# A change to a kernel

A Trainium2 kernel in raw Bass. Each change is traced through the code before it is run; then its result is given, and at the end why.

## The inputs

From the reference program:

~~~python
D_MODEL = 1024
BATCH = 1
SEQ = 256
DEPTH = 1
CHUNK = 64
Q_BLOCK = 128
ATT_HEADS = 8
ATT_HEAD_DIM = 64
ATT_WIDTH = ATT_HEADS * ATT_HEAD_DIM
IDX_HEADS = 8
IDX_DIM = 64
TOPK_MAX = 256
REL_BUCKETS = 32
REL_MAX_DIST = 1024
CONV_CH = 512
CONV_WIDTH = 31
N_BRANCH = 2
PEER_HEADS = 8
N_KEYS = 128
N_EXPERTS = N_KEYS * N_KEYS
PEER_QDIM = 256
PEER_HALF = PEER_QDIM // 2
PEER_TOPK = 16
PEER_TOKEN_BLOCK = 128
PLE_DIM = 256
EPS = 1e-6
IN_WIDTHS = (ATT_WIDTH, ATT_WIDTH, ATT_WIDTH, IDX_HEADS * IDX_DIM, IDX_DIM, IDX_HEADS, 2 * CONV_CH, N_BRANCH * D_MODEL)
IN_TOTAL = 3 * ATT_WIDTH + IDX_HEADS * IDX_DIM + IDX_DIM + IDX_HEADS + 2 * CONV_CH + N_BRANCH * D_MODEL
CTX_LEN = 256
GRID_W = 64
D_MIX = D_MODEL
D_CONV = D_MIX // 2
D_RWKV = D_MIX - D_CONV
RWKV_HEAD = 64
RWKV_HEADS = D_RWKV // RWKV_HEAD
W_LORA = 64
A_LORA = 64
G_LORA = 128
N_DIR = 2
D_FF = ((8 * D_MODEL // 3 + 127) // 128) * 128
PROJ = 3 * D_CONV + 3 * D_RWKV + W_LORA + A_LORA + G_LORA
def setup_inputs(seed=0):
    out = dict(first_inputs(seed))
    for name, value in second_inputs(seed + 1).items():
        if name != "x":
            out[name + "_2"] = value
    return out
def setup_inputs(seed=0):
    import zlib
    import numpy as np
    out = dict(_drawn_inputs(seed))
    spreads = {}
    factors = {'rel_bias': 3.026,
     'b_gate': 5.868,
     'q_norm_g': 3.935,
     'k_norm_g': 4.287,
     'conv_ln_b': 3.869,
     'ple_norm_g': 6.212,
     'ctx_2': 8.0,
     'c_ctx_2': 8.0,
     'ada_b_2': 4.541,
     'rw_w0_2': 3.631,
     'rw_w_up_2': 8.0,
     'rw_a0_2': 2.868,
     'rw_k_k_2': 24.172,
     'rw_k_a_2': 8.0,
     'rw_ln_g_2': 5.931,
     'rw_ln_b_2': 64.0,
     'ffn_conv_b_2': 40.77,
     'norm2_g_2': 3.113}
    for name, (base, spread) in spreads.items():
        noise = np.random.default_rng([zlib.crc32(name.encode()), seed]).standard_normal(out[name].shape)
        drawn = base * np.exp(spread * noise) if base else spread * noise
        out[name] = __import__('jax').numpy.asarray(drawn.astype(out[name].dtype))
    for name, factor in factors.items():
        out[name] = (out[name] * factor).astype(out[name].dtype)
    return out
~~~

## The kernel

This version passes the check below. Parts that the changes do not touch are left out, as marked.

~~~python
from contextlib import ExitStack
import math
import numpy as np
import concourse.bass as bass
from concourse import mybir
F32 = mybir.dt.float32
U32 = mybir.dt.uint32
ALU = mybir.AluOpType
ACT = mybir.ActivationFunctionType
AX_X = mybir.AxisListType.X
P = 128
T = 256
TB = T // P
D = 1024
DC = D // P
# ... lines 16 to 23 left out
PH, NK, PK = 8, 128, 16
NSEL = PH * PK
QUARTERS = 4
HEADS = PH // QUARTERS
# ... lines 28 to 41 left out
RING = 8
GROUP = 2
# ... lines 44 to 131 left out
    tile("ctx_k", part(w, 0, DC, K20, 512))
# ... lines 133 to 150 left out
def build(nc, dram, out_dram):
# ... lines 152 to 154 left out
    tile_at = {name: i for i, (name, _, _) in enumerate(tiles)}
    with ExitStack() as ctx:
        sems = {}
        def S(name):
            if name not in sems:
                sems[name] = ctx.enter_context(nc.semaphore(name))
            return sems[name]
        def whole(handle, shape):
            return handle[tuple(slice(0, n) for n in shape)]
        def sb(name, shape, dt=F32):
            return whole(ctx.enter_context(nc.sbuf_tensor(name, shape, dt)), shape)
# ... lines 166 to 181 left out
        actT = sb("actT", [P, DC, T])
        normed = sb("normed", [P, TB, D])
        stat = sb("stat", [P, 80])
# ... lines 185 to 189 left out
        def K(name, p=P):
            at, n = KC[name]
            return const[0:p, at:at + n]
# ... lines 193 to 195 left out
        PS = whole(ctx.enter_context(nc.psum_tensor("psum", [P, 8, 512], F32)), [P, 8, 512])
        G = [PS[:, 2 * i:2 * i + 2, :].rearrange("p i n -> p (i n)") for i in range(2)]
        AUX = PS[:, 4:8, :]
# ... lines 199 to 247 left out
        dots, gelu, acts = [r.take(RING).rearrange("p (g n) -> p g n", n=GROUP) for _ in range(3)]
# ... lines 249 to 258 left out
        qpT = chunks(16)
# ... lines 260 to 262 left out
        keysT = r.take(2 * PH * NK).rearrange("p (g n) -> p g n", g=2 * PH)
        gbc = r.take(D)
        r = rest
        sc = [r.take(2 * PH * NK).rearrange("p (g n) -> p g n", g=2 * PH) for _ in range(TB)]
# ... lines 267 to 279 left out
        spread_e, spread_g = [r.take(HEADS * PK * QUADS) for _ in range(2)]
# ... lines 281 to 286 left out
        def scan_memory(full, r, free, beside=None):
# ... lines 288 to 345 left out
        ctx_m.tiles, ctx_m.wide, ctx_m.roots = ("ctx_k", "ctx_lora", "ctx_v"), G, G[0]
# ... lines 347 to 374 left out
        for i, (_, _, parts) in enumerate(tiles):
            n_parts[i % WSLOTS] += len(parts)
            landed_at.append(16 * n_parts[i % WSLOTS])
        def sp_weights(sp):
            for i, (name, width, parts) in enumerate(tiles):
# ... lines 380 to 390 left out
                if i >= WSLOTS:
                    sp.wait_ge(S("tile_done"), i - WSLOTS + 1)
# ... lines 393 to 397 left out
        def pe_tile(pe, name, buffer=True):
            i = tile_at[name]
            _, width, parts = tiles[i]
            pe.wait_ge(S(f"landed{i % WSLOTS}"), landed_at[i])
            if buffer and i >= 2:
                pe.wait_ge(S(f"freed{i % 2}"), i // 2)
            kc = parts[0][1]
            return ring[:, i % WSLOTS, 0:kc * width].rearrange("p (k n) -> p k n", n=width), G[i % 2]
        def pe_features(pe, name, act, n_chunks=4):
            w, out = pe_tile(pe, name)
            kc = w.shape[1]
            for c in range(n_chunks):
                for k in range(kc):
                    mm = nc.tensor.matmul(out[:, c * T:(c + 1) * T], w[:, k, c * P:(c + 1) * P], act[:, k, :],
                                          start=(k == 0), stop=(k == kc - 1))
            mm.then_inc(S("tile_done"), 1)
        def pe_tokens(pe, name, act):
# ... lines 415 to 420 left out
            mm.then_inc(S("tile_done"), 1)
        def product(eng, name, chunks=4):
            i = tile_at[name]
            eng.wait_ge(S("tile_done"), i + 1)
            return G[i % 2]
        def freed(name):
            return S(f"freed{tile_at[name] % 2}")
        def feat(ps, n=4):
            return ps[:, 0:n * T].rearrange("p (c t) -> p c t", c=n)
# ... lines 430 to 441 left out
        def act_norm(act, tag, src, dst, col, ready=(), gain=False):
            blocks = TB if tag == "n6" else 1
            for b in range(blocks):
                for name, v in ready:
                    act.wait_ge(S(name), v if blocks == 1 else b + 1)
                nc.scalar.activation(dst[:, b, :], src[:, b, :], ACT.Square,
                                     accum_out=stat[:, col + b:col + b + 1]).then_inc(S("norm_squares"), 1)
            act.wait_ge(S("norm_squares"), so_far(tag, TB, TB))
            nc.scalar.activation(stat[:, col + 2:col + 4], stat[:, col:col + 2], ACT.Sqrt, scale=1.0 / D,
                                 bias=K("eps")).then_inc(S("norm_root"), 1)
            if not gain:
                act.wait_ge(S("norm_recip"), so_far(tag, 1, 1))
                nc.scalar.activation(dst[:, 0, :], src[:, 0, :], ACT.Copy,
                                     scale=stat[:, col + 4:col + 5]).then_inc(S("normed_ok"), 1)
        def dve_norm(dve, steps, tag, src, dst, col, gain=None, ready=()):
            if tag != "n6":
                for name, v in ready:
                    dve.wait_ge(S(name), v)
                nc.vector.tensor_tensor_reduce(dst[:, 1, :], src[:, 1, :], src[:, 1, :], 1.0, 0.0, ALU.mult, ALU.add,
                                               stat[:, col + 1:col + 2]).then_inc(S("norm_squares"), 1)
            dve.wait_ge(S("norm_root"), so_far(tag, 1, 1))
            nc.vector.reciprocal(stat[:, col + 4:col + 6], stat[:, col + 2:col + 4]).then_inc(S("norm_recip"), 1)
# ... lines 464 to 509 left out
        def pe_project(pe):
            pe.wait_ge(S("const_in"), 16)
            pe.wait_ge(S("rel_in"), 32)
            nc.tensor.matmul(AUX[0:AH, 0, 0:3 * P], relb, onehot, start=True, stop=True).then_inc(S("rel_pe"), 1)
# ... lines 514 to 529 left out
            mm.then_inc(S("tile_done"), 1)
# ... lines 531 to 604 left out
        def act_first(act):
# ... lines 606 to 609 left out
            nc.scalar.copy(hbias, AUX[0:AH, 0, 0:3 * P]).then_inc(S("rel_cp"), 1)
# ... lines 611 to 614 left out
            nc.scalar.activation(sg, feat(product(act, "glu_g")), ACT.Sigmoid).then_inc(freed("glu_g"), 1)
            for g, name in enumerate(("q", "k")):
                nc.scalar.copy(qk[:, 2 * g:2 * g + 2, :], toks(product(act, name))).then_inc(freed(name), 1)
            act.wait_ge(freed("k"), tile_at["k"] // 2 + 1)
            act.wait_ge(freed("q"), tile_at["q"] // 2 + 1)
            nc.scalar.activation(qksq, qk, ACT.Square).then_inc(S("qk_sq"), 1)
            nc.scalar.copy(vtok, toks(product(act, "v"))).then_inc(freed("v"), 1)
            act.wait_ge(S("toep_pe"), 1)
            nc.scalar.copy(toep, AUX[:, :, :].rearrange("p i (h t) -> p (i h) t", h=2)).then_inc(S("toep_cp"), 1)
            act.wait_ge(S("qk_ss"), 1)
            nc.scalar.activation(qks, qks, ACT.Sqrt, scale=1.0 / HD, bias=K("eps")).then_inc(S("qk_rt"), 1)
            nc.scalar.copy(qiT, feat(product(act, "qi"))).then_inc(freed("qi"), 1)
            out = product(act, "kiwi")
            nc.scalar.copy(kiT, out[:, 0:T])
            nc.scalar.copy(wi, out[:, 512:512 + TB * AH].rearrange("p (b n) -> p b n", b=TB)).then_inc(freed("kiwi"), 1)
            act.wait_ge(freed("kiwi"), tile_at["kiwi"] // 2 + 1)
            act.wait_ge(freed("qi"), tile_at["qi"] // 2 + 1)
# ... lines 632 to 641 left out
            def gates_of(i):
# ... lines 643 to 646 left out
                ins.then_inc(freed(f"gate{i}"), 1)
# ... lines 648 to 650 left out
            nc.scalar.activation(lnr, AUX[:, 1, 0:T], ACT.Sqrt, bias=K("eps")).then_inc(S("cv_rt"), 1)
            nc.scalar.copy(silu_0, silu_c[:, 0, :]).then_inc(S("silu_c"), 1)
# ... lines 653 to 656 left out
            for b in range(TB):
# ... lines 658 to 663 left out
                nc.scalar.copy(prT[:, 0:m, :], AUX[:, 0:m // 4, :].rearrange("p i (h t) -> p (i h) t", t=P)).then_inc(
                    S("pt_cp"), 1)
                act.wait_ge(S("av_pe"), b + 1)
                nc.scalar.copy(attT[:, :, b * P:(b + 1) * P],
                               AUX[:, 0, :].rearrange("p (c t) -> p c t", c=4)).then_inc(S("av_cp"), 1)
        def dve_first(dve, st):
# ... lines 670 to 680 left out
            dve.wait_ge(freed("glu_g"), tile_at["glu_g"] // 2 + 1)
            nc.vector.tensor_tensor(upad[:, :, TAPS - 1:], ps, sg, ALU.mult).then_inc(freed("glu_a"), 1)
            dve.wait_ge(freed("glu_a"), tile_at["glu_a"] // 2 + 1)
# ... lines 684 to 704 left out
            nc.vector.tensor_scalar(kT, AUX[:, 2:4, :].rearrange("p i (c t) -> p (i c) t", t=T), C("k_g"), None,
                                    ALU.mult).then_inc(S("kT_cp"), 1)
            for b in range(TB):
# ... lines 708 to 720 left out
                hide = K("hide").rearrange("p (b t) -> p b t", b=TB)[:, b, 0:n]
# ... lines 722 to 731 left out
            st.link(nc.vector.tensor_tensor(ycv, ycv, AUX[:, 0:1, 0:T].to_broadcast([P, CC, T]), ALU.subtract))
# ... lines 733 to 759 left out
            for i in range(2):
                if i:
                    some(3)
                dve.wait_ge(freed("gate2"), tile_at["gate2"] // 2 + 1)
                dve.wait_ge(freed("gate3"), tile_at["gate3"] // 2 + 1)
                nc.vector.tensor_tensor(mixT[:, 4 * i:4 * i + 4, :], feat(product(dve, f"conv_out{i}")),
                                        gates[:, DC + 4 * i:DC + 4 * i + 4, :], ALU.mult).then_inc(
                                            freed(f"conv_out{i}"), 1)
            for i in range(2):
                some(3)
                nc.vector.tensor_tensor(ysq, feat(product(dve, f"att_out{i}")), gates[:, 4 * i:4 * i + 4, :],
                                        ALU.mult).then_inc(freed(f"att_out{i}"), 1)
                dve.wait_ge(freed(f"att_out{i}"), tile_at[f"att_out{i}"] // 2 + 1)
# ... lines 773 to 779 left out
        def add_product(dve, name, tag):
            for i in range(2):
                dst = xres[:, :, 512 * i:512 * (i + 1)]
                nc.vector.tensor_tensor(dst, toks(product(dve, f"{name}{i}")), dst, ALU.add).then_inc(
                    freed(f"{name}{i}"), 1)
        def wait_freed(eng, name):
            eng.wait_ge(freed(name), tile_at[name] // 2 + 1)
# ... lines 787 to 791 left out
        def pool_first(pool):
# ... lines 793 to 799 left out
            pool.dma_start(keysT, dram["keysT"]).then_inc(S("keys_in"), 16)
# ... lines 801 to 826 left out
        normed_rows = nc.dram_tensor("normed_rows", (T, D), F32, kind="Internal").ap()
        scratch = nc.dram_tensor("bias_rows", (AH, 3 * P), F32, kind="Internal").ap()
        PER_TURN = RING // GROUP
        TURNS = NSEL // RING
        GROUPS = PER_TURN * TURNS
        SUMS = AUX[:, 0:2, :]
        SUM_READS = 3
        assert TURNS * RING == NSEL and RING % QUADS == 0 and GROUP * 2 == QUADS
        def rows_ahead(b, t, g):
            return t * RING + (NSEL * b + g * GROUP)
        def turn_slots(b, t, first=0, count=RING):
            for k in range(first, first + count):
                n = NSEL * b + k
                yield k, n % RING, t * RING + n, t + n // RING + 1
# ... lines 841 to 852 stand in the diff
            n = HEADS * PK
            for j in range(QUADS):
                mm = nc.tensor.matmul(dst[QP * j:QP * (j + 1), :], K("ident_q"), src[:, n * j:n * (j + 1)],
                                      start=True, stop=True)
            mm.then_inc(S(f"spread_{what}"), 1)
        def pe_select(pe, b, quarter):
            for _ in range(SELECT_PIECES - 1):
                yield
            for what in "eg":
                pe_spread(pe, what, QUARTERS * b + quarter, SPREAD[what])
            yield
        def quad_row(b, g):
            if b == 0:
                return (normed, high)[g // 2][:, g % 2, :]
# ... lines 867 to 870 left out
        def pe_quads(pe):
            pe.wait_ge(S("last_tokens"), 16)
            pe.wait_ge(S("ckk_dve"), 3)
            for g in range(QUADS):
                if g >= 2:
                    pe.wait_ge(S("quads_cp"), g - 1)
                for i in range(2):
                    for j in range(QUADS):
                        mm = nc.tensor.matmul(G[g % 2][QP * j:QP * (j + 1), 512 * i:512 * (i + 1)],
                                              K("ident")[:, QP * g:QP * (g + 1)], quad_last[:, 512 * i:512 * (i + 1)],
                                              start=True, stop=True)
                        if i == 1:
                            mm.then_inc(S("quads_pe"), 1)
                yield
        def act_quads(act):
            product(act, "ctx_v")
            for g in range(QUADS):
                act.wait_ge(S("quads_pe"), QUADS * (QUADS if g == QUADS - 1 else g + 1))
                nc.scalar.copy(quad_row(1, g), G[g % 2]).then_inc(S("quads_cp"), 1)
                yield
        def act_quad_tokens(act, half):
            for j in range(QUADS):
                src = normed_rows[0:P].rearrange("(g t) d -> t g d", g=QUADS)
                act.dma_start((normed, high)[half][QP * j:QP * (j + 1), :, :], src[:, 2 * half:2 * half + 2, :]).then_inc(
                    S(f"quad_in{half}"), 16)
        def pe_queries(pe):
# ... lines 897 to 946 stand in the diff
            act.wait_ge(S("gate_sub"), QUARTERS * b + quarter + 1)
            nc.scalar.activation(tsc, tsc, ACT.Exp).then_inc(S("gate_exp"), 1)
            yield
        def dve_queries(dve, st, mod):
            wait_freed(dve, "mix_out0")
            wait_freed(dve, "mix_out1")
            dve.sem_inc(S("dve_mixed"), 1)
            dve.wait_ge(S("gbc_in"), 16)
            dve_norm(dve, st, "n2", xres, normed, 8, gain=gbc)
            copy_turned_plain(dve, "n2")
            for _ in mod:
                pass
            dve.wait_ge(S("ada_used"), 6 * DC)
            st.settle()
# ... lines 961 to 971 left out
        def copy_turned_plain(dve, tag):
            for i in (1, 3):
                dve.wait_ge(S("turn_pe"), so_far(tag, DC // 2, i + 1))
                nc.vector.tensor_copy(actT[:, 2 * i:2 * i + 2, :],
                                      aux[i].rearrange("p (c t) -> p c t", c=2)).then_inc(S("turn_dve"), 1)
        def dve_select(dve, st, b, quarter):
            heads = range(quarter * PH // QUARTERS, (quarter + 1) * PH // QUARTERS)
            n_h = len(heads)
            n_s = 2 * n_h
            scores = sc[b][:, 2 * heads[0]:2 * heads[-1] + 2, :]
            turn = QUARTERS * b + quarter
            dve.wait_ge(S("sc_cp"), TB * quarter + b + 1)
# ... lines 984 to 1004 left out
            for a in range(PK // 2):
                n = PK // (a + 1)
# ... lines 1007 to 1012 left out
            n = PK // 2
            st.run(nc.vector.tensor_tensor(cs[:, :, at:at + n], v[:, :, 0, n:PK],
                                           v[:, :, 1, 0:1].to_broadcast([P, n_h, n]), ALU.add))
            st.run(nc.vector.scalar_tensor_tensor(ci[:, :, at:at + n], ix[:, :, 0, n:PK], float(NK),
# ... lines 1017 to 1036 left out
            nc.vector.tensor_tensor(tsc, tsc, bc(gsum, P, n_h, PK), ALU.subtract).then_inc(S("gate_sub"), 1)
            for h in range(n_h):
                if h:
                    yield
                st.link(nc.vector.tensor_tensor(eq, K("iota").unsqueeze(1).to_broadcast([P, PK, NCAND]),
                                                bc(tposf[:, h, :], P, PK, NCAND), ALU.is_equal))
                st.link(nc.vector.tensor_tensor(eq, eq, ci[:, h:h + 1, :].to_broadcast([P, PK, NCAND]), ALU.mult))
                st.link(nc.vector.tensor_reduce(eif[:, h * PK:(h + 1) * PK], eq, AX_X, ALU.add))
            es = slice(heads[0] * PK, (heads[-1] + 1) * PK)
            n = n_h * PK
            quad = K("quad").unsqueeze(1).to_broadcast([P, n, QUADS])
            nc.vector.tensor_tensor(spread_e.rearrange("p (n g) -> p n g", g=QUADS), bc(eif, P, n, QUADS), quad,
                                    ALU.mult).then_inc(S("spread_e_in"), 1)
            if turn == 0:
                dve.wait_ge(S("spread_e"), 1)
                nc.vector.tensor_copy(eidx[:, b, es], FIRST["e"]).then_inc(S("eidx_ok"), 1)
            yield
            dve.wait_ge(S("gate_exp"), turn + 1)
            st.link(nc.vector.tensor_reduce(gsum, tsc, AX_X, ALU.add))
            st.link(nc.vector.reciprocal(gsum, gsum))
            st.link(nc.vector.tensor_tensor(tsc, tsc, bc(gsum, P, n_h, PK), ALU.mult))
# ... lines 1058 to 1062 left out
            if turn:
                dve.wait_ge(S("spread_e"), turn + 1)
                nc.vector.tensor_copy(eidx[:, b, es], SPREAD["e"]).then_inc(S("eidx_ok"), 1)
            dve.wait_ge(S("spread_g"), turn + 1)
            nc.vector.tensor_copy(gate[:, b, es], (SPREAD if turn else FIRST)["g"]).then_inc(S("gates_done"), 1)
            dve.wait_ge(S("gates_done"), turn + 1)
            yield
        def pool_rows(pool):
            for n in range(TB * NSEL):
                b, i = divmod(n, NSEL)
                if i % (NSEL // QUARTERS) == 0:
                    pool.wait_ge(S("eidx_ok"), QUARTERS * b + i // (NSEL // QUARTERS) + 1)
# ... lines 1075 to 1095 left out
        def act_group(act, b, t, g, count):
            act.wait_ge(S("dots_ok"), t * PER_TURN + (GROUPS * b + g + 1))
            nc.scalar.activation(gelu[:, g, 0:count], dots[:, g, 0:count], ACT.Gelu_apprx_tanh).then_inc(S("gelu_ok"), 1)
            if isinstance(t, int):
                act.wait_ge(S("gates_done"), QUARTERS * b + (t * RING + g * GROUP + count - 1) // (NSEL // QUARTERS) + 1)
            act.wait_ge(S("gelu_ok"), t * PER_TURN + (GROUPS * b + g + 1))
            for j in range(count):
                nc.scalar.activation(acts[:, g, j:j + 1], gelu[:, g, j:j + 1], ACT.Copy,
                                     scale=gate[:, b, bass.ds(t * RING + (g * GROUP + j), 1)]).then_inc(S("acts_ok"), 1)
            for k, pos, n, filled in turn_slots(b, t, g * GROUP, count):
                j = k - g * GROUP
                act.wait_ge(S("acts_ok"), rows_ahead(b, t, g) + j + 1)
                nc.scalar.activation(diag[:, pos, :], K("ident_q"), ACT.Copy,
# ... lines 1109 to 1122 left out
        def groups_of_rows(eng, group, b, first, last):
            while first < last:
                t, g = divmod(first, PER_TURN)
                if g or t == 0 or last - first < 2 * PER_TURN:
                    group(eng, b, t, g, GROUP)
                    first += 1
                else:
                    end = min(last // PER_TURN, TURNS - 1)
                    if group is act_group:
                        eng.wait_ge(S("gates_done"), TB * QUARTERS)
                    with eng.Fori(t, end) as i:
                        for g in range(PER_TURN):
                            group(eng, b, i, g, GROUP)
                    first = PER_TURN * end
        def pe_rows(pe, b, first, last):
            if first == 0:
# ... lines 1139 to 1145 stand in the diff
            half = P // 2
            for dst, src, i in ((slice(0, P), slice(0, P), 0), (slice(0, half), slice(half, P), 1), (slice(half, P), slice(0, half), 1)):
                x = xres[dst, b, 512 * i:512 * (i + 1)]
                nc.vector.tensor_tensor(x, x, SUMS[src, i, :], ALU.add).then_inc(S("sums_read"), 1)
        def act_ple(act):
            act_norm(act, "n3", xres, normed, 16, ready=[("sums_read", SUM_READS * TB)])
            copy_turned(act, "n3", aux, lambda c: C("ple_g", c), None, actT, 0)
            for i in range(2):
                nc.scalar.activation(sgate[:, :, 512 * i:512 * (i + 1)], toks(product(act, f"ple_gate{i}")),
                                     ACT.Sigmoid).then_inc(freed(f"ple_gate{i}"), 1)
        def dve_ple(dve, st):
            dve_norm(dve, st, "n3", xres, normed, 16, ready=[("sums_read", SUM_READS * TB)])
            copy_turned(dve, "n3", aux, lambda c: C("ple_g", c), None, actT, 1)
            for i in range(2):
# ... lines 1160 to 1164 left out
        def pe_ple(pe):
# ... lines 1166 to 1168 left out
            for i in range(2):
                pe_tokens(pe, f"ple_gate{i}", actT)
# ... lines 1171 to 1173 left out
        def act_ple_proj(act):
            for i in range(2):
                nc.scalar.copy(pproj[:, :, 512 * i:512 * (i + 1)], toks(product(act, f"ple_proj{i}"))).then_inc(
                    freed(f"ple_proj{i}"), 1)
                yield
            for g in range(2):
                act.wait_ge(S("gatebc_pe"), g + 1)
                nc.scalar.copy(gatebc[:, g, :], gate_bank(g)).then_inc(S("gatebc_ok"), 1)
                yield
        def pe_ple_proj(pe):
# ... lines 1184 to 1189 left out
            for g, first in enumerate((2 * DC, 5 * DC)):
                wait_freed(pe, f"ple_proj{g}")
                for c in range(DC):
                    mm = nc.tensor.matmul(gate_bank(g)[:, c * P:(c + 1) * P],
                                          modT[:, first + c, 0:1].to_broadcast([P, P]), K("ident"), start=True, stop=True)
                mm.then_inc(S("gatebc_pe"), 1)
                yield
        def gate_bank(g):
            return G[tile_at[f"ple_proj{g}"] % 2]
        NORMS = dict(x1=(0, 0, 0, "norm1_g"), ctx=(1, 0, 1, "norm1_g"), x2=(2, 3 * DC, 0, "norm2_g"))
        def sp_ctx(sp):
            wait_freed(sp, "mix_out1")
            act_load(sp, "lora", loraup, dram["lora_up"].rearrange("d p n -> p d n"))
            sp.wait_ge(S("sc_pe"), QUARTERS * TB)
# ... lines 1204 to 1208 left out
        def modulated(norm):
            g, first, n, _ = NORMS[norm]
# ... lines 1211 to 1224 left out
        class Solve:
            def __init__(self, eng, full):
                self.eng, self.t = eng, "x" if full else "c"
                self.events = dict(pe=pe_events(full), dve=dve_events(full), act=act_events(full))
            def sem(self, who):
                return S(f"{self.t}_{who}_solve")
# ... lines 1231 to 1234 left out
        def banks_of(full):
            return [PS[:, i:i + 2, :] for i in ((0, 2, 4, 6) if full else (0, 2, 6))]
# ... lines 1237 to 1243 left out
        def woven(pieces, steps, at):
            for k, _ in enumerate(pieces):
                if k in at:
                    next(steps)
        def pe_scan_common(pe, m, t):
# ... lines 1249 to 1253 left out
            for j in range(TB):
                for c in range(RC):
                    mm = nc.tensor.transpose(m.wide[1][:, j * 512 + c * P:j * 512 + (c + 1) * P],
                                             m.v[:, c, j * P:(j + 1) * P], K("ident"))
# ... lines 1258 to 1264 left out
        def head_rows(dst, src):
            for b in range(TB):
                for c in range(RC):
                    at = 2 * (RC * b + c)
                    mm = nc.tensor.matmul(dst[:, at:at + 2], src[:, c, b * P:(b + 1) * P], K("head_mean2"), start=True, stop=True)
            return mm
        def heads_over_rows(dst):
            for b in range(TB):
                for c in range(RC):
                    for h in range(2):
                        at = 2 * (RC * b + c) + h
                        mm = nc.tensor.matmul(dst[HD * h:HD * (h + 1), c * T + b * P:c * T + (b + 1) * P],
                                              per_head[:, at:at + 1].to_broadcast([P, HD]), K("ident"), start=True, stop=True)
            return mm
        def act_scan_common(act, m, t):
            yield
            act.wait_ge(S(t + "vt_pe"), 1)
            nc.scalar.copy(m.vtok, toks(m.wide[1])).then_inc(S(t + "vt_cp"), 1)
# ... lines 1283 to 1288 left out
        def dve_scan_common(dve, st, m, t):
# ... lines 1290 to 1305 left out
            nc.vector.tensor_tensor(m.kk, m.kk, feat(m.roots), ALU.mult).then_inc(S(t + "kk_dve"), 1)
# ... lines 1307 to 1345 left out
        def act_direction(act, m, t, d):
# ... lines 1347 to 1374 left out
            for i, dst in ((1, m.atok), (3, m.ktok)):
                act.wait_ge(S(t + "tok_pe"), 3 * d + i)
                nc.scalar.copy(dst, toks(m.wide[0])).then_inc(S(t + "tok_a"), 1)
# ... lines 1378 to 1515 left out
        def act_pair(act, m, t, d, j):
# ... lines 1517 to 1524 left out
            nc.scalar.copy(m.sX[:, :, :, 0:HD], m.atok[:, j, :].rearrange("p (q g n) -> p g q n", q=RC, g=2)).then_inc(
# ... lines 1526 to 1528 left out
            nc.scalar.copy(m.sX[:, :, :, HD:P], heads_of(bk[2], 256)).then_inc(sv_.sem("act"), 1)
            for n in range(SOLVE_LEVELS - 1):
                if n == 1:
                    sv_.wait("dve", pair, "V0")
                if n < SOLVE_LEVELS - 2:
                    sv_.wait("pe", pair, f"ST{n}")
                    nc.scalar.copy(m.sAT[:, (n + 1) % 2], heads_of(bk[0], 0)).then_inc(sv_.sem("act"), 1)
                sv_.wait("pe", pair, f"S{n}")
                nc.scalar.copy(m.sA[:, (n + 1) % 2], heads_of(bk[1], 0)).then_inc(sv_.sem("act"), 1)
# ... lines 1538 to 1540 left out
            nc.scalar.copy(m.sX[:, 1], four_of(bk[1][:, 1, :])).then_inc(sv_.sem("act"), 1)
            yield
            sv_.wait("dve", pair, "M")
            nc.scalar.copy(by_chunks(m.N, d, j), heads_of(PS[:, 0:2, :], 256)).then_inc(sv_.sem("act"), 1)
            yield
        def dve_pair(dve, st, m, t, d, j):
# ... lines 1547 to 1574 left out
            nc.vector.tensor_tensor(dst, dst, heads_of(PS[:, 0:2, :], 0), ALU.add).then_inc(sv_.sem("dve"), 1)
# ... lines 1576 to 1634 left out
        def pe_ctx_in(pe):
            pe.wait_ge(S("eidx_ok"), SPREAD_BEFORE)
            pe.wait_ge(S("gates_done"), SPREAD_BEFORE)
# ... lines 1638 to 1654 left out
            for name, n_chunks in (("ctx_k", 4), ("ctx_v", 4), ("ctx_lora", 1)):
                w, out = pe_tile(pe, name)
                for c in range(n_chunks):
                    for k in range(DC):
                        mm = nc.tensor.matmul(out[:, c * T:(c + 1) * T], w[:, k, c * P:(c + 1) * P], actT[:, k, :],
                                              start=(k == 0), stop=(k == DC - 1))
                        if c == n_chunks - 1 and k == DC - 1:
                            mm.then_inc(S("tile_done"), 1)
# ... lines 1663 to 1665 left out
        def act_ctx_in(act):
            act.wait_ge(S("mod_ok"), 1)
            act.wait_ge(S("tile_done"), tile_at["peer_q3"] + 1)
# ... lines 1669 to 1675 left out
            nc.scalar.copy(ctx_m.k, feat(product(act, "ctx_k"))).then_inc(freed("ctx_k"), 1)
            for _ in range(5):
                yield
            nc.scalar.copy(ctx_m.v, feat(product(act, "ctx_v"))).then_inc(freed("ctx_v"), 1)
# ... lines 1680 to 1682 left out
        def act_lora(act, m, t, name):
# ... lines 1684 to 1687 left out
            nc.scalar.copy(m.lora[64:P, 0, :], ps[64:P, 0:T]).then_inc(freed(name), 1)
        def dve_ctx_in(dve, st):
            dve.wait_ge(S("tile_done"), tile_at["peer_q3"] + 1)
# ... lines 1691 to 1722 left out
        def act_x_in(act):
# ... lines 1724 to 1726 left out
            def take(name, dst):
                nc.scalar.copy(dst, feat(product(act, name))).then_inc(freed(name), 1)
# ... lines 1729 to 1742 left out
        def dve_x_in(dve, st):
# ... lines 1744 to 1756 left out
            nc.vector.tensor_tensor(u, u, ps, ALU.mult).then_inc(freed("x_cx"), 1)
# ... lines 1758 to 1773 left out
        def pe_y(pe):
# ... lines 1775 to 1804 left out
            out_steps(pairs[TB * RC:]).then_inc(S("tile_done"), 1)
# ... lines 1806 to 1841 left out
        def act_y(act):
            act.wait_ge(S("gn_var"), 1)
            nc.scalar.activation(per_head, GV[:, 0:16], ACT.Sqrt, bias=K("gn_eps")).then_inc(S("gn_rt"), 1)
# ... lines 1845 to 1868 left out
        def add_gated(dve, st, name, gate_, temps):
            dve.wait_ge(S("gatebc_ok"), 2)
            for i in range(2):
                tmp = temps[i].rearrange("p c t -> p (c t)").rearrange("p (b n) -> p b n", b=TB)
                cols = slice(512 * i, 512 * (i + 1))
                nc.vector.tensor_tensor(tmp, toks(product(dve, f"{name}{i}")),
                                        gatebc[:, gate_:gate_ + 1, cols].to_broadcast([P, TB, 512]),
                                        ALU.mult).then_inc(freed(f"{name}{i}"), 1)
                wait_freed(dve, f"{name}{i}")
                nc.vector.tensor_tensor(xres[:, :, cols], xres[:, :, cols], tmp, ALU.add).then_inc(S(name + "_ok"), 1)
        def pe_ff(pe):
            pe_turn(pe, "n5", normed, aux, ready=[("rw_out_ok", 2)])
            turned(pe, "n5")
            for i in range(FC // 2):
                pe_features(pe, f"up{i}", actT)
            n_tiles = (FC + 3) // 4
            for i in range(n_tiles):
                w, _ = pe_tile(pe, f"down{i}", buffer=False)
# ... lines 1887 to 1890 left out
                for k, b in whole_tile:
# ... lines 1892 to 1895 left out
                    if f == FC - 1 or i < n_tiles - 1 and (k, b) == whole_tile[-1]:
                        mm.then_inc(S("tile_done"), 1)
        def act_ff(act):
            act_norm(act, "n5", xres, normed, 40, ready=[("rw_out_ok", 2)])
            gain, shift = modulated("x2")
            copy_turned(act, "n5", aux, gain, shift, actT, 0)
            act.wait_ge(S("img_zero"), 1)
            act_load(act, "fg", fgbc, dram["final_g"].partition_broadcast(P))
            for i in range(FC // 2):
                ps = product(act, f"up{i}")
# ... lines 1906 to 1908 left out
                for c in range(2):
                    nc.scalar.copy(img[:, at + c, 1:GR + 1, 1:GW + 1],
# ... lines 1911 to 1915 left out
        def dve_ff(dve, st):
# ... lines 1917 to 1920 left out
            copy_turned(dve, "n5", aux, gain, shift, actT, 1)
            for i in range(FC // 2):
# ... lines 1923 to 1939 left out
                ps = product(dve, f"up{i}")
# ... lines 1941 to 1943 left out
                ins.then_inc(freed(f"up{i}"), 1)
                wait_freed(dve, f"up{i}")
                dve.sem_inc(S("ff_ok"), 2)
        def dve_end(dve, st):
            last = f"down{(FC + 3) // 4 - 1}"
            for b in range(TB):
                dve.wait_ge(S("tile_done"), tile_at[last] + 1 + b)
                st.link(nc.vector.tensor_tensor(normed[:, b, :], AUX[:, 2 * b:2 * b + 2, :].rearrange("p i n -> p (i n)"),
# ... lines 1952 to 1963 left out
        def stage(pe=None, act=None, dve=None, pieces=1):
            order.append(("stage", dict(pe=pe, act=act, dve=dve), pieces))
        def scan_stages(m, t):
            def one(pe, act, dve, pieces, *a, joined=(), rest=0):
                return dict(pe=lambda e: pe(e, m, t, *a), act=act and (lambda e: act(e, m, t, *a)),
                            dve=lambda e, st: dve(e, st, m, t, *a), pieces=pieces, joined=joined, rest=rest)
            def in_turns(steps, counts):
                for n in counts:
                    for _ in range(n):
                        next(steps, None)
                    yield
            def direction(d):
                return dict(pe=lambda e: in_turns(pe_direction(e, m, t, d), (1, 0, 0, 0, 0, 0, 1, 0, 2)),
                            act=lambda e: in_turns(act_direction(e, m, t, d), (1, 1, 1, 2, 2, 0, 3, 0, 1)),
                            dve=lambda e, st: in_turns(dve_direction(e, st, m, t, d), (1, 1, 2, 1 + d, 2, 2, 2, 1, 1)),
                            pieces=9)
# ... lines 1980 to 1985 left out
        SPREAD_BEFORE = 2
        def select_stage(b, quarter):
            return dict(pe=lambda pe: pe_select(pe, b, quarter), act=lambda act: act_select(act, b, quarter), dve=lambda dve, st: dve_select(dve, st, b, quarter),
                        pieces=SELECT_PIECES)
# ... lines 1990 to 1994 left out
        beside = [select_stage(b, q) for b in range(TB) for q in range(QUARTERS) if b or q]
        n_first = len(beside)
        pieces = [[] for _ in range(SELECT_EVERY * (n_first - 1) + SELECT_PIECES)]
        for i, f in enumerate(beside):
            for k in range(f["pieces"]):
                pieces[SELECT_EVERY * i + k].append((i, k))
        early = [dict(act=act_ctx_norm, dve=dve_ctx_norm, pieces=1),
                 dict(pe=pe_ctx_in, act=act_ctx_in, dve=dve_ctx_in, pieces=17)]
        scan = list(scan_stages(ctx_m, "c"))
        early.append(scan.pop(0))
        early.append(dict(pe=pe_quads, act=act_quads, pieces=QUADS))
        turn = SELECT_EVERY * (SPREAD_BEFORE - 2) + SELECT_PIECES
        for f in early:
            for k in range(f["pieces"]):
                pieces[turn].append((len(beside), k))
# ... lines 2010 to 2015 stand in the diff
        for i, f in enumerate(beside[n_first:], n_first):
            for k in range(f["pieces"]):
                if k in f.get("joined", ()):
                    pieces[-1].append((i, k))
                else:
                    pieces.append([(i, k)])
            pieces += [[]] * f.get("rest", 0)
        n_groups = TB * GROUPS
        pieces[GROUPS + 4].append((len(beside), 0))
        beside.append(dict(act=act_ple_load, pieces=1))
        assert len(pieces) < n_groups, len(pieces)
        order.append(("beside", beside, pieces))
        stage(pe=pe_ple, act=act_ple, dve=dve_ple)
        stage(pe=pe_x_in, act=act_x_in, dve=dve_x_in)
# ... lines 2030 to 2042 left out
        def run_order(engine, call, rows_of, rows_end):
            for kind, *what in order:
                if kind == "stage":
                    functions, _ = what
                    if functions[engine] is not None:
                        for _ in call(functions[engine]) or ():
                            pass
                    continue
                beside, pieces = what
                going = [call(f[engine]) if f.get(engine) is not None and f["pieces"] > 1 else f.get(engine)
                         for f in beside]
                lag = 0 if engine == "pe" else 1
                turn, ended = 0, None
                while turn < n_groups:
                    b, first = divmod(turn, GROUPS)
                    at = turn - lag
                    if len(pieces) + lag <= turn < (b + 1) * GROUPS:
# ... lines 2060 to 2066 left out
                    if last == GROUPS:
                        if b + 1 == TB:
                            rows_end(b)
                        else:
                            assert last == first + 1
                            ended = b
                    for i, k in pieces[at] if 0 <= at < len(pieces) else ():
                        if beside[i]["pieces"] > 1:
                            if going[i] is not None:
                                next(going[i], None)
                        elif going[i] is not None:
                            for _ in call(going[i]) or ():
                                pass
                    turn += last - first
        block = ctx.enter_context(nc.Block())
        @block.sync
        def _(sp):
# ... lines 2084 to 2087 left out
        def _(pe):
            run_order("pe", lambda f: f(pe), lambda b, i, j: pe_rows(pe, b, i, j), lambda b: None)
        @block.scalar
        def _(act):
            run_order("act", lambda f: f(act), lambda b, i, j: groups_of_rows(act, act_group, b, i, j), lambda b: None)
        @block.vector
        def _(dve):
# ... lines 2095 to 2098 left out
        def _(pool):
            pool_first(pool)
            pool_rows(pool)
def kernel(**inputs):
# ... lines 2103 to 2132 left out
    arrays = {
# ... lines 2134 to 2138 left out
        "keysT": np.ascontiguousarray(a["peer_sub_keys"][0].reshape(2 * PH, NK, P).transpose(2, 0, 1)),
# ... lines 2140 to 2158 left out
~~~

## The check

Each version is built for the chip and then run in the instruction-level simulator with its race detector on. The run must end, and the outputs must be finite and agree with the reference within bounds. A version can fail by a data race, a semaphore race, a deadlock, NaN or inf, wrong values, a read of memory that it has not written, or a refusal by the build. The simulator fills memory that was never written with NaN and refuses most reads of bytes that still belong to an earlier tile.

## Change 1, to the kernel above

~~~diff
--- before.py
+++ after.py
@@ -841,12 +841,13 @@
         SELECT_PIECES = 10
         SELECT_EVERY = 8
         def score_bank(quarter, b):
-            return 2 * (quarter % 2) + b
+            return 2 + b
         SPREAD = {what: AUX[:, 2 + i, 0:HEADS * PK] for i, what in enumerate("eg")}
-        FIRST = {"e": AUX[:, 0, 0:HEADS * PK], "g": PS[:, 2 * (tile_at["ctx_k"] % 2), 0:HEADS * PK]}
-        assert tile_at["ctx_k"] == tile_at["peer_q2"] + 2
+        FIRST = {what: AUX[:, i, 0:HEADS * PK] for i, what in enumerate("eg")}
         def pe_spread(pe, what, turn, dst):
             pe.wait_ge(S(f"spread_{what}_in"), turn + 1)
+            if turn:
+                pe.wait_ge(S("sc_cp"), QUARTERS * TB)
             if turn:
                 pe.wait_ge(S("eidx_ok" if what == "e" else "gates_done"), turn)
             src = spread_e if what == "e" else spread_g
@@ -897,50 +898,72 @@
             pe_turn(pe, "n2", normed, aux)
             turned(pe, "n2")
             pe.wait_ge(S("keys_in"), 16)
-            for i in range(QUARTERS + 1):
-                if i == QUARTERS - 1:
-                    pe_spread(pe, "e", 0, FIRST["e"])
-                if i < QUARTERS:
-                    pe_features(pe, f"peer_q{i}", actT)
+            for i in range(QUARTERS - 2):
+                pe_features(pe, f"peer_q{i}", actT)
+                pe_scores(pe, i)
+            for c in pe_features_by_chunk(pe, f"peer_q{QUARTERS - 2}", actT):
+                if c in (1, 2):
+                    pe_spread(pe, "eg"[c - 1], 0, FIRST["eg"[c - 1]])
+        def pe_scores(pe, i):
+            wait_freed(pe, f"peer_q{i}")
+            for b in range(TB):
                 if i:
-                    wait_freed(pe, f"peer_q{i - 1}")
-                    if i == QUARTERS - 1:
-                        pe_spread(pe, "g", 0, FIRST["g"])
-                        pe.wait_ge(S("eidx_ok"), 1)
-                    for b in range(TB):
-                        if i > 2:
-                            pe.wait_ge(S("sc_cp"), TB * (i - 3) + b + 1)
-                        for g in range(4 * i - 4, 4 * i):
-                            mm = nc.tensor.matmul(AUX[:, score_bank(i - 1, b), (g % 4) * P:(g % 4 + 1) * P],
-                                                  qpT[:, g, b * P:(b + 1) * P], keysT[:, g, :], start=True, stop=True)
-                        mm.then_inc(S("sc_pe"), 1)
+                    pe.wait_ge(S("sc_cp"), TB * (i - 1) + b + 1)
+                for g in range(4 * i, 4 * i + 4):
+                    mm = nc.tensor.matmul(AUX[:, score_bank(i, b), (g % 4) * P:(g % 4 + 1) * P],
+                                          qpT[:, g, b * P:(b + 1) * P], keysT[:, g, :], start=True, stop=True)
+                mm.then_inc(S("sc_pe"), 1)
+        def pe_features_by_chunk(pe, name, act):
+            w, out = pe_tile(pe, name)
+            for c in range(4):
+                for k in range(DC):
+                    mm = nc.tensor.matmul(out[:, c * T:(c + 1) * T], w[:, k, c * P:(c + 1) * P], act[:, k, :],
+                                          start=(k == 0), stop=(k == DC - 1))
+                if c == 3:
+                    mm.then_inc(S("tile_done"), 1)
+                yield c
+        def pe_late_queries(pe):
+            pe_scores(pe, QUARTERS - 2)
+            for _ in pe_features_by_chunk(pe, f"peer_q{QUARTERS - 1}", actT):
+                yield
+            pe_scores(pe, QUARTERS - 1)
+            yield
         def act_queries(act):
             wait_freed(act, "mix_out0")
             act_norm(act, "n2", xres, normed, 8, ready=[("dve_mixed", 1)], gain=True)
             copy_turned(act, "n2", aux, None, None, actT, 0)
             act.wait_ge(S("normed_ok"), so_far("n2", TB, TB))
             act.dma_start(normed_rows.rearrange("(b p) d -> p b d", p=P), normed).then_inc(S("normed_out"), 16)
-            for i in range(QUARTERS + 1):
-                if i < QUARTERS:
-                    nc.scalar.copy(qpT[:, 4 * i:4 * i + 4, :], feat(product(act, f"peer_q{i}"))).then_inc(
-                        freed(f"peer_q{i}"), 1)
-                if i == 1:
+            for i in range(QUARTERS - 2):
+                act_query(act, i)
+                if i == 0:
                     act.wait_ge(S("ada_used"), 6 * DC)
-                if i:
-                    for b in range(TB):
-                        act.wait_ge(S("sc_pe"), TB * (i - 1) + b + 1)
-                        nc.scalar.copy(sc[b][:, 4 * i - 4:4 * i, :],
-                                       AUX[:, score_bank(i - 1, b), :].rearrange("p (g n) -> p g n", n=P)).then_inc(
-                            S("sc_cp"), 1)
-                if i == 1:
+                act_scores(act, i)
+                if i == 0:
                     act.wait_ge(S("normed_out"), 16)
                     act.wait_ge(S("turn_pe"), so_far("n2", DC // 2, DC // 2))
                     for half in range(2):
                         act_quad_tokens(act, half)
-                if i == 2:
-                    for _ in act_select(act, 0, 0):
-                        pass
-                    nc.scalar.activation(gelu[:, 0, 0:1], K("eps"), ACT.Gelu_apprx_tanh)
+            for _ in act_select(act, 0, 0):
+                pass
+            nc.scalar.activation(stat[:, 60:61], K("eps"), ACT.Gelu_apprx_tanh)
+            act_query(act, QUARTERS - 2)
+        def act_query(act, i):
+            nc.scalar.copy(qpT[:, 4 * i:4 * i + 4, :], feat(product(act, f"peer_q{i}"))).then_inc(freed(f"peer_q{i}"), 1)
+        def act_scores(act, i):
+            for b in range(TB):
+                act.wait_ge(S("sc_pe"), TB * i + b + 1)
+                nc.scalar.copy(sc[b][:, 4 * i:4 * i + 4, :],
+                               AUX[:, score_bank(i, b), :].rearrange("p (g n) -> p g n", n=P)).then_inc(S("sc_cp"), 1)
+        def act_late_queries(act):
+            act_scores(act, QUARTERS - 2)
+            yield
+            for _ in range(2):
+                yield
+            act_query(act, QUARTERS - 1)
+            yield
+            act_scores(act, QUARTERS - 1)
+            yield
         def act_select(act, b, quarter):
             for _ in range(5):
                 yield
@@ -1139,7 +1162,8 @@
                 if b:
                     pe.wait_ge(S("sums_read"), SUM_READS * b)
                 else:
-                    pe.wait_ge(S("sc_cp"), 4 * TB)
+                    pe.wait_ge(S("eidx_ok"), 1)
+                    pe.wait_ge(S("gates_done"), 1)
             groups_of_rows(pe, pe_group, b, first, last)
         def dve_rows_out(dve, b):
             dve.wait_ge(S("row_used"), NSEL * (b + 1))
@@ -2010,6 +2034,9 @@
                 turn += 1
             beside.append(f)
         assert turn <= len(pieces)
+        for k in range(QUARTERS + 1):
+            pieces[k].append((len(beside), k))
+        beside.append(dict(pe=pe_late_queries, act=act_late_queries, pieces=QUARTERS + 1))
         n_first = len(beside)
         beside += scan
         beside += [dict(pe=pe_ple_proj, act=act_ple_proj, pieces=4)]
~~~

### Trace

1. The hunks in order.
 - `score_bank` becomes `2 + b`, so scores always use AUX[2] and AUX[3], PSUM banks 6 and 7. `FIRST` becomes AUX[0] and AUX[1], banks 4 and 5. One assert goes. `pe_spread` gains a wait `sc_cp >= 8` for turn above 0.
 - `pe_queries` runs q0, scores 0, q1, scores 1, then q2 by chunks with spreads after chunks 1 and 2. `pe_late_queries` takes scores 2, q3 and scores 3.
 - `act_queries` is split the same way. The `ada_used` wait and the quad token loads lose the q1 copy in front of them. The dummy Gelu writes stat[:, 60:61].
 - `pe_rows` for b = 0 waits `eidx_ok >= 1` and `gates_done >= 1` instead of `sc_cp >= 8`.
 - A beside entry with 5 pieces is added at pieces[0..4].

2. Banks in `pe_queries`. Scores 0 writes banks 6 and 7 with no `sc_cp` wait. Could the n2 turn still be read there? `turned(pe, "n2")` stands before q0, whose matmuls read all eight chunks of `actT`. Those chunks come from the turn copies, such as `tensor_copy(actT[...], aux[i]...)`. The body of `turned` is unseen, but q0 needs exactly those copies. Scores 1 waits `TB * 0 + b + 1`, so `sc_cp` 1 for b = 0 and 2 for b = 1: each bank's quarter 0 copy has ended.
 Scores 2 waits for 3 and 4, scores 3 for 5 and 6. The ACT increments come as q0b0, q0b1, q1b0, q1b1 and so on, so the counts name the right copies.

3. The first spreads. PE does chunks 0 and 1 of q2, then waits `spread_e_in >= 1`. DVE gets there from `dve_select(0,0)`, which needs `sc_cp >= 1`. ACT gives that in `act_scores(0)`. DVE then waits `spread_e >= 1`, given by this spread, copies `FIRST["e"]` and waits `gate_exp >= 1`.
 ACT order is query 0, scores 0, query 1, scores 1, select(0,0), query 2. Select waits `gate_sub >= 1`, issued by DVE before `spread_e_in`. `act_scores(1)` needs `sc_pe` 3 and 4, which PE issues before q2. `act_query(2)` waits on q2's `tile_done` only after Exp. PE's wait on `spread_g_in` after chunk 2 is therefore met and no ring closes.
 PSUM: spread e is in bank 4 and g in bank 5, so DVE's read of e is not in the bank of the g write. Chunks 0 and 1 of q2 have finished their accumulation in their own G bank. Each spread matmul has `start=True` and `stop=True` on its own quadrant, and no group is open in banks 4 and 5 then, so cleared bits cannot hurt an open group.

4. Does the row accumulation collide with `FIRST`? SUMS is AUX[:, 0:2], the same banks 4 and 5. PE now waits `eidx_ok >= 1` (the DVE read of bank 4) and `gates_done >= 1` (the read of bank 5), both incremented by the reading copies. The removed `sc_cp >= 8` guarded score copies that used AUX[0..1] in old quarters 0 and 2. With `2 + b` none does.
 The score matmuls of quarters 2 and 3 now run between row matmuls. They clear bits only in banks 6 and 7 by the bank-wide zero region of the Trainium skill's page "PSUM — Partial Sum Buffer". Query 3 goes to G, banks 0 to 3. The open sums in 4 and 5 are kept.

5. The late generator by hand, PE side (lag 0). Turn 0: row group 0, then piece 0: `wait_freed` peer_q2, scores 2, chunk 0 of q3. Turns 1, 2 and 3: chunks 1, 2 and 3, the last with `tile_done`. Turn 4: scores 3. That is five `next` calls for `pieces=QUARTERS + 1`.
 ACT (lag 1): turn 1: scores 2, needs `sc_pe` 5 and 6 from PE turn 0. Turns 2 and 3: empty yields. Turn 4: query 3. Turn 5: scores 3, needs `sc_pe` 7 and 8 from PE turn 4.
 Is there a cycle with the rows? PE row group 4 needs ACT group 4, which ACT issues at turn 4 before its piece 3. ACT piece 3 needs PE's turn 3 piece; PE group 3 needs ACT group 3, issued at ACT turn 3. PE turn 4's `wait_freed` peer_q3 is met by ACT turn 4. Each wait points to an earlier place.

6. G reuse for q3. `pe_tile` waits `freed >= i // 2`, the copy of q1, two tiles back; `act_query(1)` is long issued. Its output is read by `act_query(3)` after `tile_done`. The tile order stays q2, q3, ctx_k, since the early entries start at `turn = 8*0 + 10 = 10`, after piece 4.

7. Selection. `dve_select(0,1)` at piece 0 needs `sc_cp` 3, done before the rows. Quarter 2 starts at piece 8 with `sc_cp` 5; quarter 3 at piece 16 with 7. ACT reached 8 at its turn 5. The PE spread for turn 1 is in piece 9 and waits `sc_cp >= 8` before writing banks 6 and 7, where scores stood; this closes the new overlap of `SPREAD` with late scores. The following turns wait `eidx_ok` and `gates_done` for the previous reads.

8. Life of `actT`, `qpT` and `keysT`. They are now read by PE during row groups 0 to 4. `actT` is next rewritten in ctx_in; both `act_ctx_in` and `dve_ctx_in` wait `tile_done >= peer_q3 + 1`. SP's load of `ctx` in `sp_ctx` waits `sc_pe >= 8`, the last read of `keysT` and `qpT`.
 Do row buffers overlap them? Pool gathers begin at `eidx_ok` 1, which in the passing order also preceded scores 2 and 3, and the printed DVE waits gave no order after those scores for `dots` either. `diag` is different: ACT used to write it after `sc_pe` 8 and now writes it before. Its allocation is left out, so an alias cannot be shown.
 `sp_ctx` loads could hold up nothing here, as rows 0 to 4 need only Pool gathers and the quad tokens.

9. The moved ACT waits. `ada_used >= 6 * DC` comes before `act_scores(0)`, as before it came ahead of the first `sc` write; DVE finishes `mod` before its own wait and the printed part needs no score. The quad loads overwrite `normed` and `high`: the waits `normed_out >= 16` and all n2 turns cover `normed`. They lose only the q1 `tile_done`; the former owner of `high` is left out.

10. stat[:, 60:61] lies inside [P, 80], and no printed norm column (8, 16, 40, each up to six wide) covers 60. It is an SBUF write by ACT with a constant input, legal. Some norm columns are unseen; ACT is strict FIFO as the skill's "TensorE: Matmul & The Clock Gate" states, so later ACT increments cover that write.

11. List bookkeeping. The late entry is appended before `n_first = len(beside)`, so the scan loop does not add it again; its index `len(beside)` is read before the append. DVE has no function for it and `f.get(engine)` gives None, which is skipped.

12. Weighing. No printed line gives a fault. The riskiest new access is the row sums starting in banks 4 and 5 while selection results were just there, closed by `pe.wait_ge(S("gates_done"), 1)` together with `eidx_ok`; next is SPREAD on the score banks, closed by the `sc_cp` wait of 8. What remains is an unseen alias of `diag` or `high`, which would be a data race. The forecast is a pass.

Verdict before the run: it passes the check (chance of passing: 79 in 100).

### Result

The version passed the check. It also gave the right result on a Trainium2 chip.

## Why change 1 passed

A near version failed with a data race:

~~~text
PsumBankConflict: PSUM bank conflict (core 0): Activation READ(psum) and the earlier DVE READ(psum) both use PSUM bank 2, partitions 0-31, and nothing orders them: the earlier instruction is DVE instruction #422 and engine Activation is only synchronized with DVE instructions through #421.
Prior Instruction I-9113 : DVE TensorCopy wait:S[spread_g]>=1 out=[dt.float32@arena_set+256:[[35488, 128], [1, 32]]] in=[dt.float32@psum_set+1024:[[4096, 128], [1, 32]]]  update:S[gates_done]++1
Current Instruction I-6600 : ACT TensorCopy wait:S[tile_done]>=20 out=[dt.float32@arena_set+22808:[[35488, 128], [1, 1024]]] in=[dt.float32@psum_set+1024:[[4096, 128], [1, 1024]]]  update:S[freed1]++1
~~~

From that version to this one:

~~~diff
--- before.py
+++ after.py
@@ -844,6 +844,5 @@
             return 2 + b
         SPREAD = {what: AUX[:, 2 + i, 0:HEADS * PK] for i, what in enumerate("eg")}
-        FIRST = {"e": AUX[:, 0, 0:HEADS * PK], "g": PS[:, 2 * (tile_at["ctx_k"] % 2), 0:HEADS * PK]}
-        assert tile_at["ctx_k"] == tile_at["peer_q2"] + 2
+        FIRST = {what: AUX[:, i, 0:HEADS * PK] for i, what in enumerate("eg")}
         def pe_spread(pe, what, turn, dst):
             pe.wait_ge(S(f"spread_{what}_in"), turn + 1)
@@ -948,5 +947,5 @@
             for _ in act_select(act, 0, 0):
                 pass
-            nc.scalar.activation(gelu[:, 0, 0:1], K("eps"), ACT.Gelu_apprx_tanh)
+            nc.scalar.activation(stat[:, 60:61], K("eps"), ACT.Gelu_apprx_tanh)
             act_query(act, QUARTERS - 2)
         def act_query(act, i):
@@ -1165,4 +1164,5 @@
                 else:
                     pe.wait_ge(S("eidx_ok"), 1)
+                    pe.wait_ge(S("gates_done"), 1)
             groups_of_rows(pe, pe_group, b, first, last)
         def dve_rows_out(dve, b):
~~~

The first gate spread is the fragile spot. PE now issues it inside peer_q2, after chunk 2, before ACT copies that tile.

In the near version `FIRST["g"]` was `PS[:, 2 * (tile_at["ctx_k"] % 2), ...]`. The message places it at `psum_set+1024`, which is bank 2. The ACT copy waits `tile_done>=20` and updates `freed1`, so it reads tile 19, peer_q2, in G[1], banks 2 and 3. DVE's copy that increments `gates_done` and this ACT copy both read bank 2 with no wait between them. The PSUM page forbids this even for two reads. The code also shows that the spread would overwrite 32 columns of chunk 0 before the copy. Before the change, PE did `wait_freed(pe, f"peer_q{i - 1}")` ahead of that spread.

Now `FIRST = {what: AUX[:, i, 0:HEADS * PK] ...}` puts the two spreads in banks 4 and 5, away from G. Those are the banks of `SUMS`, so the row sums need both DVE reads finished. `pe.wait_ge(S("eidx_ok"), 1)` covers bank 4 and the added `pe.wait_ge(S("gates_done"), 1)` covers bank 5. The score tiles stay in banks 6 and 7.

The trace in hindsight. The forecast was right. Steps 3 and 4 decided it: `FIRST` is in banks 4 and 5, apart from peer_q2's G bank, and row sums start there only after `eidx_ok` and `gates_done` reach 1. Step 3 did not spell out that the old G address would now clash with peer_q2's copy. Recounted and right: five late pieces, ACT's query 3 at turn 4 and scores 3 at turn 5, the spread in piece 9, early work from piece 10. Steps 2, 8, 9 and 10 leaned on left-out lines: the body of `turned`, where `diag` and `high` lie, and the other `stat` columns. The pass settles those doubts for the simulator's checks; the chip run shows a right result only.

To carry over. When a PSUM scratch write moves ahead of the wait that freed its bank, check every engine that reads that bank, reads against reads included. If the scratch moves to another bank, check that the bank's next writer waits for the scratch's last read.
